# A change to a kernel

A Trainium2 kernel in Tile. Each change is traced through the code before it is run; then its result is given, and at the end why.

## The inputs

From the reference program:

~~~python
D_MODEL = 2048
BATCH = 1
SEQ = 256
DEPTH = 1
CTX_LEN = 256
GRID_W = 64
MLA_HEADS = 8
MLA_Q_RANK = 512
MLA_KV_RANK = 512
MLA_NOPE = 128
MLA_ROPE = 64
MLA_V = 128
MLA_QK = MLA_NOPE + MLA_ROPE
ROPE_BASE = 10000.0
Q_BLOCK = 128
DN_HEADS = 8
DN_DK = 128
DN_DV = 128
DN_CONV = 3
DN_CHUNK = 64
FFN_HIDDEN = 5504
FFN_CONV = 3
EPS = 1e-6
IN_SPLITS = (MLA_Q_RANK, MLA_KV_RANK, MLA_ROPE,
             DN_HEADS * DN_DK, DN_HEADS * DN_DK, DN_HEADS * DN_DV, DN_HEADS * DN_DV,
             2 * DN_HEADS, 2 * DN_HEADS, D_MODEL, D_MODEL)
IN_WIDTH = sum(IN_SPLITS)
kernel_name = 'hybrid_mla_gdn_convglu_dit'
_drawn_inputs = setup_inputs
def setup_inputs(seed: int = 0) -> dict:
    key = jax.random.key(seed)
    ks = jax.random.split(key, 32)
    L, D, H = DEPTH, D_MODEL, DN_HEADS
    f32 = jnp.float32
    def nrm(i, shape, scale):
        return jax.random.normal(ks[i], shape, f32) * scale
    def gain(i, n):
        return 1.0 + 0.01 * jax.random.normal(ks[i], (L, n), f32)
    dt = jnp.exp(jax.random.uniform(ks[20], (L, 2, H), f32, math.log(1e-3), math.log(1e-1)))
    dt_bias = dt + jnp.log(-jnp.expm1(-dt))
    a_log = jnp.log(jax.random.uniform(ks[21], (L, 2, H), f32, 1.0, 16.0))
    return {
        'x': nrm(0, (BATCH, SEQ, D), 1.0),
        'c': nrm(1, (BATCH, D), 1.0),
        'ctx': nrm(2, (BATCH, CTX_LEN, D), 1.0),
        'c_ctx': nrm(3, (D,), 1.0),
        'w_ada': nrm(4, (L, D, 6 * D), 0.5 * D ** -0.5),
        'b_ada': nrm(5, (L, 6 * D), 0.01),
        'norm_mix': gain(6, D),
        'w_in': nrm(7, (L, D, IN_WIDTH), D ** -0.5),
        'q_a_norm': gain(8, MLA_Q_RANK),
        'w_q_b': nrm(9, (L, MLA_Q_RANK, MLA_HEADS * MLA_QK), MLA_Q_RANK ** -0.5),
        'kv_a_norm': gain(10, MLA_KV_RANK),
        'w_kv_b': nrm(11, (L, MLA_KV_RANK, MLA_HEADS * (MLA_NOPE + MLA_V)), MLA_KV_RANK ** -0.5),
        'q_norm': gain(12, MLA_QK),
        'k_norm': gain(13, MLA_QK),
        'w_o_mla': nrm(14, (L, MLA_HEADS * MLA_V, D), (MLA_HEADS * MLA_V) ** -0.5),
        'dn_conv': nrm(15, (L, DN_CONV, DN_HEADS * (2 * DN_DK + DN_DV)), DN_CONV ** -0.5),
        'dn_a_log': a_log,
        'dn_dt_bias': dt_bias,
        'dn_o_norm': gain(16, DN_DV),
        'w_o_dn': nrm(17, (L, DN_HEADS * DN_DV, D), (DN_HEADS * DN_DV) ** -0.5),
        'w_out': nrm(18, (L, D, D), D ** -0.5),
        'norm_ffn': gain(19, D),
        'w_ffn_up': nrm(22, (L, D, 2 * FFN_HIDDEN), D ** -0.5),
        'ffn_conv': nrm(23, (L, FFN_CONV, FFN_HIDDEN), FFN_CONV ** -0.5),
        'w_ffn_down': nrm(24, (L, FFN_HIDDEN, D), FFN_HIDDEN ** -0.5),
    }
def setup_inputs(seed=0):
    import zlib
    import numpy as np
    out = dict(_drawn_inputs(seed))
    spreads = {}
    factors = {'ctx': 3.594,
     'b_ada': 5.844,
     'norm_mix': 8.0,
     'q_a_norm': 29.332,
     'w_q_b': 4.249,
     'kv_a_norm': 30.094,
     'q_norm': 24.539,
     'k_norm': 28.008,
     'dn_a_log': 2.811,
     'dn_o_norm': 33.951,
     'norm_ffn': 37.729}
    for name, (base, spread) in spreads.items():
        noise = np.random.default_rng([zlib.crc32(name.encode()), seed]).standard_normal(out[name].shape)
        drawn = base * np.exp(spread * noise) if base else spread * noise
        out[name] = jnp.asarray(drawn.astype(out[name].dtype))
    for name, factor in factors.items():
        out[name] = (out[name] * factor).astype(out[name].dtype)
    return out
~~~

## The kernel

This version passes the check below. Parts that the changes do not touch are left out, as marked.

~~~python
from contextlib import ExitStack
import concourse.bass as bass
import concourse.tile as tile
from concourse import mybir
from concourse.masks import make_identity
from concourse._compat import with_exitstack
F32 = mybir.dt.float32
F32R = mybir.dt.float32r
AF = mybir.ActivationFunctionType
ALU = mybir.AluOpType
AX = mybir.AxisListType
PSUM = bass.MemoryType.PSUM
DRAM = bass.MemoryType.DRAM
P = 128
D = 2048
KD = D // P
T = 256
HEADS = 8
FF = 5504
NFF = FF // P
EPS = 1e-6
NEG = -1.0e9
N1 = 3
G3 = 96 + 256 * N1
GR = 1024
GH = 512
NR = 5
NH = 6
AD = 0.55
GD0 = 2
SC = 7500
ON = 3000
CA = 3000
# ... lines 34 to 43 stand in the diff
R0 = 1.3
R1 = 1.0
ADB = 4000
SCALE = 192.0 ** -0.5
@with_exitstack
def hybrid_block(ctx: ExitStack, tc: tile.TileContext, io, dbg=None):
    nc = tc.nc
    act, dve, pool, sync = nc.scalar, nc.vector, nc.gpsimd, nc.sync
    class Ordered:
        def __init__(self, engine):
            self.engine, self.pinned = engine, False
        def __getattr__(self, name):
            f = getattr(self.engine, name)
            def issue(*a, **k):
                i = f(*a, **k)
                if self.pinned:
                    tc.keep_in_program_order(i)
                return i
            return issue
    pe, oact, odve = (Ordered(e) for e in (nc.tensor, nc.scalar, nc.vector))
    osync = Ordered(nc.sync)
    oact.pinned = odve.pinned = osync.pinned = True
    def pool_(name, bufs, side="left"):
        return tc.tile_pool(name=name, bufs=bufs, side=side, reuse_waits="tile")
    const = ctx.enter_context(pool_("const", 1))
    ad = ctx.enter_context(pool_("ad", 1))
    hp = ctx.enter_context(pool_("hp", 1))
    wr = ctx.enter_context(pool_("wr", 2))
    psm = ctx.enter_context(tc.tile_pool(name="psm", bufs=4, space=PSUM))
    psa = ctx.enter_context(tc.tile_pool(name="psa", bufs=4, space=PSUM))
    dram = ctx.enter_context(tc.tile_pool(name="dram", bufs=1, space=DRAM))
    def dump(name, ap):
        if dbg is not None and name in dbg:
            sync.dma_start(dbg[name], ap)
    ident = const.tile([P, P], F32, name="ident")
    make_identity(nc, ident)
    ones = const.tile([P, 1], F32, name="ones")
    dve.memset(ones, 1.0)
    onesr = const.tile([P, P], F32R, name="onesr")
# ... lines 83 to 97 stand in the diff
        act.copy(hi, raw)
        dve.tensor_tensor(out=lo, in0=raw, in1=hi, op=ALU.subtract)
    def raw_w(src):
        n = src.shape[1]
        raw = wr.tile([P, GR], F32, tag="raw", name="raw", bufs=NR)[:, :n]
        sync.dma_start(raw, src)
        return raw
    def load_w(src):
        g = []
        for o in range(0, src.shape[1], GR):
            raw = raw_w(src[:, o : min(o + GR, src.shape[1])])
            for i in range(0, raw.shape[1], GH):
                n = min(GH, raw.shape[1] - i)
                hi = wp.tile([P, GH], F32R, tag="whi", name="whi", bufs=NH)[:, :n]
                lo = wp.tile([P, GH], F32R, tag="wlo", name="wlo", bufs=NH)[:, :n]
                split(raw[:, i : i + n], hi, lo)
                g.append((hi, lo))
        return lambda o, m=P: tuple(w[:, o % GH : o % GH + m] for w in g[o // GH])
    def lazy_w(src):
        cur = [None, None]
        def W(o, m=P):
            if cur[0] != o // GR:
                cur[:] = o // GR, load_w(src[:, o // GR * GR : min(o // GR * GR + GR, src.shape[1])])
            return cur[1](o % GR, m)
        return W
    def mm_hl(ps, M, w, x, first, last):
        hi, lo = w
        xf = x.rearrange("p a b -> p (a b)")
        if last and not first:
            pe.matmul(ps[:M, :T], lo, x[:, 0, :], start=False, stop=False)
            pe.matmul(ps[:M, :], hi, xf, start=False, stop=True)
        else:
            pe.matmul(ps[:M, :], hi, xf, start=first, stop=False)
            pe.matmul(ps[:M, :T], lo, x[:, 0, :], start=False, stop=last)
    def col_sum(out, x, w, start=True, stop=True):
        for j in range(4):
            js = slice(32 * j, 32 * j + 32)
            pe.matmul(out[js], x[:, js], w, start=start, stop=stop)
    def rsq(pl, out, in_, n):
        pool.tensor_tensor(out=out, in0=in_, in1=half.broadcast_to([P, n]), op=ALU.pow)
    def row_diag(pl, r, n):
        rh = pl.tile([P, n], F32R, tag="rb_h", name="rb_h")
        rl = pl.tile([P, n], F32, tag="rb_l", name="rb_l")
        dve.tensor_copy(rh, r)
        dve.tensor_tensor(out=rl, in0=r, in1=rh, op=ALU.subtract)
        idb = ident.unsqueeze(1).broadcast_to([P, n, P])
        dgs = []
        for v in (rh, rl):
            dg = pl.tile([P, n, P], F32R, tag="rb_d", name="rb_d", bufs=2)
            dve.tensor_tensor(out=dg, in0=idb, in1=v.unsqueeze(2).broadcast_to([P, n, P]), op=ALU.mult)
            dgs.append(dg)
        return dgs
    def row_spread(ps, dgs, n):
        for k, dg in enumerate(dgs):
            pe.matmul(ps[:, : n * P], onesr, dg.rearrange("p a b -> p (a b)"), start=k == 0, stop=k == 1)
    def row_bcast(pl, ps, r, n):
        row_spread(ps, row_diag(pl, r, n), n)
    class Rms:
        def __init__(self, pl, K, ns):
            self.pl, self.K, self.n, self.k = pl, K, 2 * ns, 0
            self.ss = psa.tile([P, 4], F32, tag="aux", name="ss")
        def add(self, *xs):
            sq = self.pl.tile([P, 2, T], F32, tag="sq", name="sq")
            for s, x in enumerate(xs):
                act.activation(sq[:, s], x, AF.Square)
            self.add_sq(sq)
        def add_sq(self, sq):
            sqf = sq.rearrange("p a b -> p (a b)")
            for t in range(self.n):
                col_sum(self.ss[:, t : t + 1], sqf[:, t * P : (t + 1) * P], ones[:, 0:1], self.k == 0 and t == 0, self.k == self.K - 1 and t == self.n - 1)
            self.k += 1
        def finish(self, mul, out):
            n, pl = self.n, self.pl
            ms = pl.tile([P, 4], F32, tag="ms", name="ms", bufs=1)[:, :n]
            dve.tensor_scalar(out=ms, in0=self.ss[:, :n], scalar1=mul, scalar2=EPS, op0=ALU.mult, op1=ALU.add)
            rsq(pl, ms, ms, n)
            bc_ps = psa.tile([P, 512], F32, tag="aux", name="bc_ps")
            for t in range(n):
                pe.matmul(bc_ps[:, t * P : t * P + P], ms[:, t : t + 1].broadcast_to([P, P]), ident, start=True, stop=True)
            if out is not None:
                act.copy(out.rearrange("p a b -> p (a b)"), bc_ps[:, : n * P])
            return bc_ps
    def rms_bcast(pl, K, src, mul, out):
        r = Rms(pl, K, len(src(0)))
        for k in range(K):
            r.add(*src(k))
        r.finish(mul, out)
    class Side:
        def __init__(self, gen):
            self.gen, self.owed = gen, 0
        def __call__(self, ns):
            self.owed += ns
            while self.gen is not None and self.owed > 0:
                cost = next(self.gen, None)
                if cost is None:
                    self.gen = None
                else:
                    self.owed -= cost
        def finish(self):
            self(1 << 60)
    adaT = const.tile([P, 64], F32, name="adaT")
    def ada_rest():
        def load(i):
            w = wr.tile([P, GR], F32, tag="raw", name="rawa", bufs=NR)
            c, n = divmod(i, 32)
            sync.dma_start(w, io["wada2"][c, (n // 16 + c) % 2, n % 16])
            return w
        parts = ad.tile([P, 2, 16], F32, name="parts")
        half, ahead = None, load(0)
        for i in range(128):
# ... lines 208 to 218 stand in the diff
                ahead = load(i + 1)
            dve.tensor_tensor_reduce(out=w, in0=w, in1=sch, scale=1.0, scalar=0.0, op0=ALU.mult, op1=ALU.add, accum_out=parts[:, h, j : j + 1])
            if n == 31:
                cs = slice(16 * c, 16 * c + 16)
                dve.tensor_tensor(out=adaT[:, cs], in0=parts[:, 0], in1=parts[:, 1], op=ALU.add)
                dve.tensor_tensor(out=adaT[:, cs], in0=adaT[:, cs], in1=bada[:, 32 + 16 * c : 48 + 16 * c], op=ALU.add)
                ada.done = c + 1
            yield 1300
    pH = ctx.enter_context(ExitStack())
    ph = pH.enter_context(pool_("ph", 1, "right"))
    xl = hp.tile([P, KD, T], F32, tag="x16", name="xl")
    mid = ctx.enter_context(pool_("mid", 1))
    pA = ctx.enter_context(ExitStack())
    pa = pA.enter_context(pool_("pa", 1))
    pA2 = ctx.enter_context(ExitStack())
    pa2 = pA2.enter_context(pool_("pa2", 2))
    scb = pa.tile([P, 2, D], F32, name="scb")
    shs = pa.tile([P, KD, 2], F32, name="shs")
    aas = pa.tile([P, KD, 2], F32, name="aas")
    b1 = pa.tile([P, KD], F32, name="b1")
    cv = pa.tile([P, KD, 2], F32, name="cv")
    act.dma_start(cv, io["cv"])
    xc = pa.tile([P, KD, T], F32, name="xc")
    th = pa.tile([P, KD, 2], F32, name="cth")
    act.activation(th, cv, AF.Tanh, scale=0.5)
    sc = const.tile([P, KD, 2], F32, name="sc")
    dve.scalar_tensor_tensor(out=sc, in0=th, scalar=1.0, in1=cv, op0=ALU.add, op1=ALU.mult)
    dve.tensor_scalar(out=sc, in0=sc, scalar1=0.5, scalar2=None, op0=ALU.mult)
    dve.scalar_tensor_tensor(out=b1, in0=bada[:, 16:32], scalar=1.0, in1=nmix, op0=ALU.add, op1=ALU.mult)
    csf = pa.tile([P, KD, 32], F32, name="csf")
    pool.memset(csf, 0.0)
    for s in range(2):
        dve.tensor_copy(csf[:, :, s], sc[:, :, s])
    sel = pa.tile([P, 3], F32, name="sel")
    act.dma_start(sel, io["sel"])
    def spread(s, q):
        bp = psm.tile([P, 4, P], F32, tag="mm", name="scp")
        for j in range(4):
            pe.matmul(bp[:, j], sc[:, 4 * q + j, s : s + 1].broadcast_to([P, P]), ident, start=True, stop=True)
        (oact.copy if s else odve.tensor_copy)(scb[:, s, q * 512 : q * 512 + 512], bp.rearrange("p a b -> p (a b)"))
    Sc = dram.tile([2, P, GR], F32, name="Sc")
    def load_shift(p):
        raws = []
        for m in range(4):
            raws.append(wr.tile([P, GR], F32, tag="raw", name="raw", bufs=NR))
            osync.dma_start(raws[m], io["wadab"][p, m])
        return raws
    def mod_mm(raws):
        amp = psa.tile([P, T + 4], F32, tag="aux", name="amp")
        for m in range(4):
            for j in range(4):
                pe.matmul(amp[32 * j : 32 * j + 32, :T], csf[:, 4 * m + j], raws[m][:, j * T : j * T + T], start=m == 0, stop=m == 3)
        row = pa2.tile([P, T], F32, tag="row", name="row", bufs=1)
        oact.copy(row, amp[:, :T])
        return amp, row
    def mod_cols(p, scale, amp, row):
        for j in range(2):
            col_sum(amp[:, T + 2 * j : T + 2 * j + 2], row[:, j * P : (j + 1) * P], sel[:, :2])
        for j in range(2):
            k = slice(2 * p + j, 2 * p + j + 1)
            out, mul, add = (aas, nmix[:, k], b1[:, k]) if scale else (shs, 1.0, bada[:, k])
            oact.activation(out[:, 2 * p + j], amp[:, T + 2 * j : T + 2 * j + 2], AF.Identity, bias=add, scale=mul)
    def load_scale(k):
        w = pa2.tile([P, D], F32, tag="wt", name="wt", bufs=NW)
        osync.dma_start(w, io["wadas"][k])
        return w
    scm = {}
    def scale_dot(k, s):
        if s == 0:
# ... lines 288 to 295 stand in the diff
        return gr
    def first_hi(k):
        g = [pa2.tile([P, G3], F32R, tag=n, name=n) for n in ("gh", "gl")]
        oact.copy(g[0], grs[k])
        return g
    def h_prep(k, gh, gl):
        late = k and k % 2 == 0 and k // 2 in SCP
        if late:
            odve.tensor_tensor(out=gl, in0=grs.pop(k), in1=gh, op=ALU.subtract)
        for s, xs in enumerate((xl, xc)):
            odve.scalar_tensor_tensor(out=xs[:, k], in0=xs[:, k], scalar=aas[:, k, s : s + 1], in1=(bc if k else bcp)[:, s], op0=ALU.mult, op1=ALU.mult)
        if not late:
            odve.tensor_tensor(out=gl, in0=grs.pop(k), in1=gh, op=ALU.subtract)
        for s, xs in enumerate((xl, xc)):
            oact.activation(H[s][:, k, 0], xs[:, k], AF.Identity, bias=shs[:, k, s : s + 1], scale=1.0)
        for s, xs in enumerate((xl, xc)):
            odve.scalar_tensor_tensor(out=H[s][:, k, 1], in0=xs[:, k], scalar=shs[:, k, s : s + 1], in1=H[s][:, k, 0], op0=ALU.add, op1=ALU.subtract)
    def first_mm(k, gh, gl, a, b):
        for j, (o, m) in list(enumerate(FW))[a:b]:
            hi, lo = gh[:, o : o + m], gl[:, o : o + m]
            for s in range(2):
                ps = first_ps[j][:m, s * T : s * T + T]
                pe.matmul(ps, hi, H[s][:, k, 0], start=k == 0 and s == 0, stop=False)
                pe.matmul(ps, hi, H[s][:, k, 1], start=False, stop=False)
                pe.matmul(ps, lo, H[s][:, k, 0], start=False, stop=k == KD - 1 and s == 1)
    FW = [(0, 96)] + [(96 + P * j, P) for j in range(2 * N1)]
    bc = pa.tile([P, 2, T], F32, name="bc")
    wts, shifts, grs = {}, {}, {}
    def load(*what):
# ... lines 325 to 336 stand in the diff
    def square(s, e, a, b):
        x = (xl, xc)[s][:, a:b]
        if e is oact:
            e.activation(Sq[:, a:b, s], x, AF.Square)
        else:
            e.tensor_tensor(out=Sq[:, a:b, s], in0=x, in1=x, op=ALU.mult)
    def square_sum(q):
        for j in range(4):
            pe.matmul(pss[32 * j : 32 * j + 32], ones.broadcast_to([P, 32]), Sq[:, 4 * q + j].rearrange("p a b -> p (a b)"), start=q == 0, stop=q == 3)
    def scale_mm(p):
# ... lines 347 to 366 stand in the diff
    for n in range(4):
        col_sum(msp[:, n : n + 1], bcf[:, n * P : n * P + P], sel[:, 2:3])
# ... lines 369 to 387 stand in the diff
        0: "w4 w5 g4", 1: "s2 w6 g5", 2: "w7 g6 s3", 3: "g7 w8 w9", 4: "s4 w10 g8", 5: "w11 g9", 6: "g10 s5",
# ... lines 389 to 410 stand in the diff
        if k == 13:
            tc.keep_in_program_order(act.dma_start(Sc.rearrange("h p i -> p h i"), scb[:, 0].rearrange("p (h i) -> p h i", h=2)))
    pe.pinned = False
    for s in range(2):
        dump(f"h{s}", H[s].bitcast(F32))
    def gather(ps, M, out, scale=None):
        act.copy(out, ps[:M, T:])
        dve.tensor_tensor(out=out, in0=ps[:M, :T], in1=out, op=ALU.add)
    pA2.close()
    krd = mid.tile([96, 2, T], F32, tag="krd", name="krd")
    pX = ctx.enter_context(ExitStack())
    dkx = pX.enter_context(pool_("px", 1, "right")).tile([P, 2 * N1, 2, T], F32, name="dkx")
    act.copy(krd.rearrange("p a b -> p (a b)"), first_ps[0][:96])
    for j in range(2 * N1):
        dst = dkx[:, j].rearrange("p a b -> p (a b)")
        if j % 2:
            act.copy(dst, first_ps[1 + j])
        else:
            dve.tensor_copy(dst, first_ps[1 + j])
    pA.close()
    wp = ctx.enter_context(pool_("wp", 2))
    pB = ctx.enter_context(ExitStack())
    pb = pB.enter_context(pool_("pb", 1))
    def proj(src, segs, side=lambda c: None):
        W = load_w(src)
        pss = [psm.tile([P, 512], F32, tag="mm", name="mmp") for _ in segs]
        for k in range(KD):
            for ps, s in zip(pss, segs):
                mm_hl(ps, P, W(k * P), H[s][:, k], k == 0, k == KD - 1)
            side(353 * len(segs))
        return pss
    gd = mid.tile([P, 8, 16], F32, name="gd")
    EG = pb.tile([P, 4, 2, 8, 64], F32, name="EG")
    pG = ctx.enter_context(ExitStack())
    pg = pG.enter_context(pool_("pg", 1))
    pg2 = pG.enter_context(pool_("pg2", 2))
    g2 = pg.tile([96, 8, 2, 64], F32, name="g2")
    for s in range(2):
        kv = krd[64:96, s]
        act.copy(g2[64:96, 4 * s : 4 * s + 4, 0], kv.rearrange("p (s i) -> p s i", i=64))
        act.copy(g2[64:96, 4 * s : 4 * s + 4, 1], kv[:, ::-1].rearrange("p (s i) -> p s i", i=64))
    gps = psa.tile([P, 8, 32], F32, tag="aux", name="gps")
    for st in range(8):
        pe.transpose(gps[:, st], g2[64:96, st].rearrange("p a b -> p (a b)"), ident[64:96, 64:96])
    for d in range(2):
        dve.tensor_copy(gd[64 * d : 64 * d + 64], gps[64 * d : 64 * d + 64, :, 16 * d : 16 * d + 16])
    xg = pg.tile([P, 8, 8], F32, name="xg")
    dve.tensor_tensor(out=xg, in0=gd[:, :, 0:8], in1=off["dt_bias"].unsqueeze(1).broadcast_to([P, 8, 8]), op=ALU.add)
    ax = pg.tile([P, 8, 8], F32, name="ax")
    dve.scalar_tensor_tensor(out=ax, in0=xg, scalar=-1.0, in1=xg, op0=ALU.mult, op1=ALU.max)
    u = pg.tile([P, 8, 8], F32, name="ux")
    act.activation(u, ax, AF.Exp, scale=-1.0)
    u2 = pg.tile([P, 8, 8], F32, name="u2x")
    dve.tensor_scalar(out=u2, in0=u, scalar1=2.0, scalar2=None, op0=ALU.add)
    dve.reciprocal(out=u2, in_=u2)
    z = pg.tile([P, 8, 8], F32, name="zx")
    dve.tensor_tensor(out=z, in0=u, in1=u2, op=ALU.mult)
    w2 = pg.tile([P, 8, 8], F32, name="w2x")
    dve.tensor_tensor(out=w2, in0=z, in1=z, op=ALU.mult)
    pl = pg.tile([P, 8, 8], F32, name="plx")
    dve.tensor_scalar(out=pl, in0=w2, scalar1=1.0 / 15, scalar2=None, op0=ALU.mult)
    for n in (13, 11, 9, 7, 5, 3):
        dve.scalar_tensor_tensor(out=pl, in0=pl, scalar=1.0 / n, in1=w2, op0=ALU.add, op1=ALU.mult)
    dve.scalar_tensor_tensor(out=pl, in0=pl, scalar=1.0, in1=z, op0=ALU.add, op1=ALU.mult)
    dve.tensor_scalar(out=xg, in0=xg, scalar1=0.0, scalar2=None, op0=ALU.max)
    dve.scalar_tensor_tensor(out=xg, in0=pl, scalar=2.0, in1=xg, op0=ALU.mult, op1=ALU.add)
    ea = pg.tile([P, 8], F32, name="ea")
    act.activation(ea, off["a_log"], AF.Exp)
    g = pg.tile([P, 8, 8], F32, name="gx")
    dve.scalar_tensor_tensor(out=g, in0=xg, scalar=-1.0, in1=ea.unsqueeze(1).broadcast_to([P, 8, 8]), op0=ALU.mult, op1=ALU.mult)
    beta = mid.tile([P, 8, 8], F32, name="beta")
    act.activation(beta, gd[:, :, 8:16], AF.Tanh, scale=0.5)
    dve.tensor_scalar(out=beta, in0=beta, scalar1=1.0, scalar2=0.5, op0=ALU.add, op1=ALU.mult)
    gf = g.rearrange("p a b -> p (a b)")
    msk = vectors(pg, "masks", MASKS)
    m_le, m_lt, m_neg = (msk[n] for n in ("m_le", "m_lt", "m_neg"))
    cps = psa.tile([P, 4, 64], F32, tag="aux", name="cps")
    pe.matmul(cps[:, 0], m_le, gf, start=True, stop=True)
    pe.matmul(cps[:, 1], m_lt, gf, start=True, stop=True)
    for d in range(2):
# ... lines 491 to 542 left out
    dve.tensor_scalar(out=conv, in0=off["dn_conv"].rearrange("p (f w) -> p f w", w=3), scalar1=0.5, scalar2=None, op0=ALU.mult)
# ... lines 544 to 632 left out
    def head_inputs(h, side=lambda c: None):
        if h < N1:
            xs = [dkx[:, 2 * h], dkx[:, 2 * h + 1]]
        else:
            xs = []
            for w in ("wdk", "wdv"):
                pss = proj(io[w][h], (0, 1), side)
# ... lines 640 to 643 left out
        ps = proj(io["wdq"][h], (0,), side)[0]
# ... lines 645 to 650 left out
    def chains(*hs):
        for h in hs:
            yield from dn_head(h, *ins.pop(h))
    qax = dkx[:, 0:2].rearrange("p f s t -> p (f s) t")
    pe.pinned = True
    for heads, nxt in (((3, 0), (4, 1)), ((4, 1), (5, 2)), ((5, 2), (6,)), ((6,), (7,)), ((7,), ())):
        main = sum(5650 if h < N1 else 28200 for h in nxt) or 22600
# ... lines 658 to 661 left out
        for h in nxt:
            ins[h] = head_inputs(h, side)
        if not nxt:
            for f in range(4):
                gather(proj(io["wqa"][f], (0,), side)[0], P, qax[:, f])
# ... lines 667 to 696 left out
    def off_diagonal():
# ... lines 698 to 702 left out
        def load(q):
            rs = slice(4 * q, 4 * q + 4)
            uo = pi.tile([P, 4, 32], F32, tag="uo", name="uo", bufs=2)
            sync.dma_start(uo, Uo[:, :, rs].rearrange("g j r i -> (g j) r i"))
            xd = pi.tile([P, 2, 4, 32], F32, tag="xd", name="xd", bufs=2)
            for n in range(2):
                sync.dma_start(xd[:, n], Xq[2 * n, rs].rearrange("r g j c -> (g j) r c"))
            return uo, xd
        ahead = load(0)
        yield OD
        for q in range(8):
            uo, xd = ahead
            if q < 7:
                ahead = load(q + 1)
# ... lines 717 to 734 left out
    def gate_fin(ps, out, fin):
        x = pz.tile([P, T], F32, tag="zx", name="zx")
        gather(ps, P, x)
        if fin is None:
            act.activation(x, x, AF.Tanh, scale=0.5)
# ... lines 740 to 742 left out
    def gate_tiles(jobs):
        for w, f, out, fin in jobs:
            W = lazy_w(io[w][f])
# ... lines 746 to 753 left out
    dve.tensor_scalar(out=onh, in0=off["o_norm"], scalar1=0.5, scalar2=None, op0=ALU.mult)
    def z_fin(x):
        t = pz.tile([P, T], F32, tag="zx", name="zt")
        act.activation(t, x, AF.Tanh, scale=0.5)
        dve.scalar_tensor_tensor(out=x, in0=t, scalar=1.0, in1=x, op0=ALU.add, op1=ALU.mult)
        act.activation(x, x, AF.Copy, scale=onh)
# ... lines 760 to 765 left out
    rope = vectors(pc, "rope", ROPE)
# ... lines 767 to 778 left out
    dve.tensor_tensor(out=qkn, in0=off["qn_n"], in1=off["kn_n"], op=ALU.mult)
# ... lines 780 to 787 left out
    dve.tensor_scalar(out=krf[0:64], in0=krd[0:64], scalar1=off["kn_r"][0:64], scalar2=None, op0=ALU.mult)
    rp = psa.tile([64, T], F32, tag="aux", name="rp")
    pe.matmul(rp, perm[0:64, 0:64], krf[0:64, 0], start=True, stop=True)
    dve.tensor_scalar(out=perm, in0=perm, scalar1=off["qn_r"], scalar2=None, op0=ALU.mult)
# ... lines 792 to 798 left out
    for f in range(4):
        pss = proj(io["wkva"][f], (0, 1))
# ... lines 801 to 832 left out
    def mla_project(b):
        W = lazy_w(io["wkvb"][b])
# ... lines 835 to 868 left out
        def q_tile(j):
# ... lines 870 to 874 left out
            if j < 2:
                act.activation(qts[j][:, 0], qx, AF.Copy, scale=qkn)
# ... lines 877 to 895 left out
        W = lazy_w(io["wqb"][b])
        qts = [pc2.tile([P, 2, T], F32R, tag=f"qt{j}", name="qt") for j in range(3)]
        qsq = pc2.tile([P, 3, T], F32, tag="qsq", name="qsq", bufs=1)
        for _ in sc0:
# ... lines 900 to 902 left out
        for _ in sc1:
# ... lines 904 to 911 left out
        dve.scalar_tensor_tensor(out=qx, in0=qx, scalar=off["qn_r"], in1=cosT, op0=ALU.mult, op1=ALU.mult)
# ... lines 913 to 918 left out
        for t in range(2):
            for j in range(3):
                col_sum(qs[:, t], qsq[:, j, t * P : (t + 1) * P], off["pick"][:, 2 * j : 2 * j + 2], j == 0, j == 2)
# ... lines 922 to 927 left out
    def mla_attend(b):
        kts, bks, V, qts, qm = pairs.pop(b)
        PTs, sx = [], {}
        def scores(h2, t):
# ... lines 932 to 941 left out
            dve.tensor_tensor_reduce(out=s_, in0=bks[h2], in1=sps, scale=1.0, scalar=-3.0e38, op0=ALU.mult, op1=ALU.max, accum_out=mx)
            rqs = qm[:, t, h2 : h2 + 1]
            dve.tensor_scalar(out=nb, in0=mx, scalar1=rqs, scalar2=-1.0, op0=ALU.mult, op1=ALU.mult)
            act.activation(s_, s_, AF.Exp, bias=nb, scale=rqs, accum_out=sm)
            dve.reciprocal(out=sm, in_=sm)
            act.activation(s_, s_, AF.Copy, scale=sm)
# ... lines 948 to 987 left out
    for b in range(4):
        at, pr = mla_attend(b), mla_project(b + 1) if b < 3 else iter(())
        for n in range(7):
            for st in (pr, at):
# ... lines 992 to 994 left out
        for _ in at:
# ... lines 996 to 999 left out
    for _ in range(4 * GD0):
# ... lines 1001 to 1013 left out
    def branch(w, wh, f, ymat, out):
# ... lines 1015 to 1018 left out
        W = load_w(io[w][f])
# ... lines 1020 to 1025 left out
        act.activation(ox, ps[:, T:], AF.Copy, scale=0.5)
# ... lines 1027 to 1166 left out
    for c in scan():
        fill(RE * c)
        ada(ADS * c)
# ... lines 1170 to 1181 left out
    for f in range(KD):
        t2 = pd3.tile([P, T], F32, tag="t2", name="t2")
        for _ in branch("wodn", 1, f, YD, t2):
# ... lines 1185 to 1191 left out
    for f in range(KD):
        W = load_w(io["wout"][f])
# ... lines 1194 to 1196 left out
        if f % 2 == 0:
            xr = pd3.tile([P, 2, T], F32, tag="xr", name="xr")
            sync.dma_start(xr, io["xT"][:, f : f + 2])
# ... lines 1200 to 1206 left out
        ada(WO)
# ... lines 1208 to 1222 left out
    def h2_tile(k):
# ... lines 1224 to 1226 left out
        act.activation(H2[:, k, 0], h, AF.Identity, bias=sh, scale=1.0)
# ... lines 1228 to 1230 left out
    for kq in range(4):
        Ws = [load_w(io[w][f][:, kq * 512 : kq * 512 + 512]) for w, f in ffn[:4]]
# ... lines 1233 to 1245 left out
    fcv = off["ffn_conv"].rearrange("p (f w) -> p f w", w=3)
    dve.tensor_scalar(out=fcv, in0=fcv, scalar1=0.5, scalar2=None, op0=ALU.mult)
    for f in range(NFF):
        xs = []
        for w in ("wgate", "wval"):
            ps = fps.get((w, f))
            if ps is None:
                W = load_w(io[w][f])
# ... lines 1254 to 1270 left out
    for f in range(KD):
        ps = psm.tile([P, 512], F32, tag="mm", name="dps")
        W = load_w(io["wdown"][f])
# ... lines 1274 to 1278 left out
        sync.dma_start(io["out"][f], yx)
# ... lines 1280 to 1282 left out
VECS = [("norm_mix", 16), ("norm_ffn", 16), ("q_a_norm", 4), ("kv_a_norm", 4), ("b_ada", 96), ("dt_bias", 8), ("a_log", 8),
        ("dn_conv", 72),         ("qn_n", 1), ("kn_n", 1), ("qn_r", 1), ("kn_r", 1), ("pick", 6), ("o_norm", 1), ("ffn_conv", 3 * NFF)]
def host(i):
# ... lines 1286 to 1301 left out
    for p in SCP:
# ... lines 1303 to 1305 left out
    kv = [wi[:, o + P * h : o + P * h + P] for h in range(N1) for o in (2112, 3136)]
# ... lines 1307 to 1355 left out
    for n, l in (("vecs", VECS), ("masks", MASKS), ("rope", ROPE)):
        a[n] = np.ascontiguousarray(np.concatenate([v[m] for m, _ in l], 1))
    return a
def kernel(**inputs):
# ... lines 1360 to 1364 left out
    io = {n[3:]: nc.dram_tensor(n, v.shape, mybir.dt.from_np(v.dtype), kind="ExternalInput").ap() for n, v in arrays.items()}
    io["out"] = nc.dram_tensor("out_0", (KD, P, T), F32, kind="ExternalOutput").ap()
    with tile.TileContext(nc) as tc:
        hybrid_block(tc, io)
    r = run_bass_kernel_spmd(nc, [arrays], core_ids=[0])
    return np.ascontiguousarray(r.results[0]["out_0"].reshape(D, T).T)[None]
~~~

## The check

Each version is built for the chip and then run in the instruction-level simulator with its race detector on. The run must end, and the outputs must be finite and agree with the reference within bounds. A version can fail by a data race, a semaphore race, a deadlock, NaN or inf, wrong values, a read of memory that it has not written, or a refusal by the build. The simulator fills memory that was never written with NaN and refuses most reads of bytes that still belong to an earlier tile. Tile gives a tile its slot at its first write; tiles of one tag take their slots in the order in which the code first writes them, while other ready work may be reordered; a deadlock over slots is found when the kernel is built.

## Change 1, to the kernel above

~~~diff
--- before.py
+++ after.py
@@ -34,10 +34,10 @@
 CB = 2000
 CC = 7000
 RE = 1.0
-ADS = 0.3
+ADS = 0.35
 OD = 8000
 OC = 4000
-WO = 2000
+WO = 1500
 IK = 7000
 NW = 4
 SCP = (0, 2, 4, 6)
@@ -83,15 +83,15 @@
     dve.tensor_copy(onesr, ones.broadcast_to([P, P]))
     half = const.tile([P, 1], F32, name="half")
     dve.memset(half, -0.5)
-    def vectors(pl, name, names, queue=sync):
+    def vectors(pl, name, names):
         t = pl.tile([P, io[name].shape[1]], F32, name=name)
-        queue.dma_start(t, io[name])
+        sync.dma_start(t, io[name])
         pos, d = 0, {}
         for nm, n in names:
             d[nm] = t[:, pos : pos + n]
             pos += n
         return d
-    off = vectors(const, "vecs", VECS, act)
+    off = vectors(const, "vecs", VECS)
     nmix, nffn, qan, kvan = off["norm_mix"], off["norm_ffn"], off["q_a_norm"], off["kv_a_norm"]
     bada = off["b_ada"]
     def split(raw, hi, lo):
@@ -208,11 +208,11 @@
             c, n = divmod(i, 32)
             h, j = (n // 16 + c) % 2, n % 16
             if h != half:
-                for _ in range(2 if i else 0):
+                for _ in range(1 if i else 0):
                     yield 1300
                 half, sch = h, ad.tile([P, GR], F32, tag="sch", name="sch")
                 sync.dma_start(sch, Sc[h])
-                for _ in range(4):
+                for _ in range(3):
                     yield 1300
             w = ahead
             if i < 127:
@@ -288,8 +288,8 @@
             scm[k] = pa2.tile([P, 2], F32, tag="scm", name="scm")
         junk = ad.tile([P, D], mybir.dt.bfloat16, tag="sch", name="junk")
         odve.tensor_tensor_reduce(out=junk, in0=wts[k], in1=scb[:, s], scale=1.0, scalar=0.0, op0=ALU.mult, op1=ALU.add, accum_out=scm[k][:, s : s + 1])
-    def scale_fin(k):
-        oact.activation(aas[:, k], scm.pop(k), AF.Identity, bias=b1[:, k : k + 1], scale=nmix[:, k : k + 1])
+        if s:
+            odve.tensor_scalar(out=aas[:, k], in0=scm.pop(k), scalar1=nmix[:, k : k + 1], scalar2=b1[:, k : k + 1], op0=ALU.mult, op1=ALU.add)
     def load_first(k):
         gr = pa2.tile([P, G3], F32, tag="gr", name="gr", bufs=3)
         osync.dma_start(gr, io["wfirst"][k])
@@ -325,12 +325,11 @@
         for kind, n in what:
             d, f = {"w": (wts, load_scale), "s": (shifts, load_shift), "g": (grs, load_first)}[kind]
             d[n] = f(n)
-    load(("w", 0))
     for q in range(4):
         ks = slice(4 * q, 4 * q + 4)
         osync.dma_start(xl[:, ks], io["xT"][:, ks])
         osync.dma_start(xc[:, ks], io["ctxT"][:, ks])
-    load(("w", 1), ("s", 0), ("g", 0), ("g", 1), ("w", 2))
+    load(("w", 0), ("w", 1), ("s", 0), ("g", 0), ("g", 1), ("w", 2), ("w", 3), ("g", 2))
     pe.pinned = True
     pss = psa.tile([P, 512], F32, tag="aux", name="pss")
     Sq = ph.tile([P, KD, 2, T], F32, tag="h", name="sq")
@@ -347,20 +346,17 @@
         return mod_mm([wts[2 * p + m // 2][:, m % 2 * GR : m % 2 * GR + GR] for m in range(4)])
     for q in range(4):
         spread(0, q)
-    square(0, oact, 0, 4)
-    square(1, odve, 0, 4)
-    for q in range(2):
+        if q % 2:
+            square(0, oact, 2 * q - 2, 2 * q + 2)
+            square(1, odve, 2 * q - 2, 2 * q + 2)
+    for q in range(4):
+        square_sum(q)
         spread(1, q)
-    for q in range(1, 3):
-        square(0, oact, 4 * q, 4 * q + 4)
-        square(1, odve, 4 * q, 4 * q + 4)
-        square_sum(q - 1)
-        spread(1, q + 1)
-    square(0, oact, 12, 16)
-    square(1, odve, 12, 14)
-    square(1, oact, 14, 16)
-    for q in range(2, 4):
-        square_sum(q)
+        if q < 2:
+            square(0, oact, 4 * q + 8, 4 * q + 12)
+            square(1, odve, 4 * q + 8, 4 * q + 12 - 2 * q)
+        if q == 1:
+            square(1, oact, 14, 16)
     bcf = bc.rearrange("p a b -> p (a b)")
     oact.copy(bcf, pss)
     msp = psa.tile([P, 4], F32, tag="aux", name="msp")
@@ -369,19 +365,18 @@
     ms = pa2.tile([P, 4], F32, tag="ms", name="ms", bufs=1)
     odve.tensor_scalar(out=ms, in0=msp, scalar1=1.0 / D, scalar2=EPS, op0=ALU.mult, op1=ALU.add)
     rsq(pa2, ms, ms, 4)
-    later = scale_mm(0)
     bc_ps = psa.tile([P, 512], F32, tag="aux", name="bc_ps")
     for n in range(4):
         pe.matmul(bc_ps[:, n * P : n * P + P], ms[:, n : n + 1].broadcast_to([P, P]), ident, start=True, stop=True)
     bcp = bc_ps.rearrange("p (a b) -> p a b", a=2)
-    mod_cols(0, True, *later)
+    mod_cols(0, True, *scale_mm(0))
     later = mod_mm(shifts[0])
     mod_cols(0, False, *later)
     H = [hp.tile([P, KD, 2, T], F32R, tag="h", name="h0"), ph.tile([P, KD, 2, T], F32R, tag="h", name="h1")]
     hk = first_hi(0)
     h_prep(0, *hk)
     oact.copy(bc, bcp)
-    load(("s", 1), ("w", 3), ("g", 2), ("g", 3))
+    load(("s", 1), ("g", 3))
     first_ps = [(psm if j < 4 else psa).tile([P, 512], F32, tag="mm" if j < 4 else "aux", name="fp") for j in range(2 * N1 + 1)]
     dots = {0: (2, 2), 1: (3, 3), 3: (6,), 4: (6, 7), 5: (7,), 7: (10,), 8: (10, 11), 9: (11,), 11: (14,), 12: (14, 15), 13: (15,)}
     loads = {
@@ -389,22 +384,26 @@
         7: "g11 w12 w13", 8: "s6 w14 g12", 9: "w15 g13", 10: "g14 s7", 11: "g15",
     }
     for k in range(KD):
+        p, late = k // 2 + 1, k % 2 and k + 1 < KD and (k + 1) // 2 in SCP
+        if k + 1 < KD:
+            nxt = first_hi(k + 1)
+            if not late and k != 1:
+                h_prep(k + 1, *nxt)
+        at = 0 if late else 4 if k == 1 else 2
+        first_mm(k, *hk, 0, at)
         later = None
-        nxt = first_hi(k + 1) if k + 1 < KD else None
-        first_mm(k, *hk, 0, 2)
-        p = (k + 2) // 2
         if k == 1 or k % 2 == 0 and 0 < k < KD - 2:
             later = p, False, *mod_mm(shifts.pop(p))
-        elif k % 2 and k + 1 < KD and (k + 1) // 2 in SCP:
-            later = (k + 1) // 2, True, *scale_mm((k + 1) // 2)
-        first_mm(k, *hk, 2, 4)
+        elif late:
+            later = p, True, *scale_mm(p)
+        first_mm(k, *hk, at, at + 2)
         if later:
             mod_cols(*later)
-        first_mm(k, *hk, 4, 2 * N1 + 1)
+        first_mm(k, *hk, at + 2, 2 * N1 + 1)
         if k + 1 < KD:
-            if k + 1 in scm:
-                scale_fin(k + 1)
-            h_prep(k + 1, *(hk := nxt))
+            if late or k == 1:
+                h_prep(k + 1, *nxt)
+            hk = nxt
         for c in dots.get(k, ()):
             scale_dot(c, int(c in scm))
         load(*((w[0], int(w[1:])) for w in loads.get(k, "").split()))
~~~

### Trace

1. Hunks in order.
 - Constants: `ADS` 0.3→0.35, `WO` 2000→1500.
 - `vectors` loses `queue`; `vecs` loads on `sync`.
 - `ada_rest`: fewer yields around the `sch` load (2→1 and 4→3); tags `sch` and `raw`.
 - `scale_fin` is removed; its formula moves into `scale_dot` at `s == 1` on DVE, writing `aas[:, k]` from `scm`, `nmix`, `b1`.
 - Loads: w0 after x, and w3 and g2 move ahead; tags `wt` (4), `gr` (3), `raw` (5).
 - Squares, `square_sum` and `spread` are re-interleaved; `Sq`, `pss`, `mm` banks.
 - `scale_mm(0)` moves behind `bc_ps`; tags `aux` (4) and `row` (1).
 - Main loop: `h_prep(k + 1)` is usually before `first_mm(k)`; `late` and `at` are new.

2. Does any caller still pass a queue? The printed calls for `masks` and `rope` pass three arguments, and `vecs` now does too. Each table has a printed call, so the removed parameter leaves no stale use. `vecs` writes a fresh const tile with no wait ahead of it. Its readers (`b1`, `nmix`, `bada`) depend on the tile, not on the queue, so the move needs no other order.

3. Do the pacing changes leave `adaT` unwritten when it is read? The half changes fall at i = 0, 16, 48, 80, 112 (at 32, 64, 96 the half repeats). Yields go from 128+20+8=156 to 128+15+4=147. For chunk 0 there are 3 fewer yields, and the `ada(WO)` calls come after `branch`. For chunk 2 (i=95) there are 7 fewer, 9100 of cost, against at most 16·500=8000 less from `WO`. The scan gives more than before. Each chunk therefore finishes no later relative to these calls than in the version before. The lines that consume `adaT` are left out. Fewer yields also shorten the time `ahead` holds a raw slot; the order of `sch` writes and reads is unchanged.

4. New `tensor_scalar`: in0 `scm` [P,2] fp32 SBUF, scalars `nmix[:, k:k+1]` and `b1[:, k:k+1]`, both fp32 [P,1], out `aas[:, k]` [P,2]. The result is scm·nmix+b1, the same as Identity with scale and bias. Two pointer scalars must share a dtype according to the Trainium skill's Vector engine page; they do. Does the pop break `int(c in scm)`? For c=2 the dots are (2,2): first s=0 creates, then s=1 pops. For c=6: k=3 gives s=0, k=4 gives s=1. For c=14: k=11, then 12. For c=15: k=12, then 13. Each c occurs exactly twice. `scm` has two slots and at most one is live in program order. The DVE read after the accumulator write is a dependency that Tile tracks on `scm`.

5. Squares. First loop: q=1 squares 0..4, q=3 squares 4..8, both sources. Second loop: q=0 has `square_sum(0)` and then squares 8..12; q=1 has `square_sum(1)`, then source 0 12..16, source 1 12..14 on DVE and 14..16 on ACT; q=2 and q=3 sum 8..12 and 12..16. Every `Sq` block is written before its sum, and start and stop remain q=0 and q=3.

6. Can pinned queues form a cycle over `mm`? PE: spread(0,0..3), sum0, spread(1,0), sum1, spread(1,1), sum2, spread(1,2), sum3, spread(1,3). The fifth bank needs DVE's copy of spread(0,0), which is first on DVE. ACT: sq 0-4, sq 4-8, copy(1,0), sq 8-12, copy(1,1), sq 12-16, sq 14-16, copy(1,2), copy(1,3). sum2 needs sq 8-12, which waits only for spread(1,0), earlier on PE. sum3 needs squares placed after copy(1,1), and spread(1,1) is earlier on PE. Every edge goes backwards in code order, so no cycle arises.

7. `aux` order: pss, msp, bc_ps, amp(scale), amp(shift), then fp 4,5,6. The fifth tile needs pss, freed by `oact.copy(bcf, pss)` earlier. The fp tiles need three of the banks of msp, bc_ps, amp(scale) and amp(shift), all last read before the loop, bc_ps by `oact.copy(bc, bcp)`. In the loop three banks stay with fp and one serves `amp`, each drained by `mod_cols` before the next. At k=1, `at`=4, and fp 4..6 already exist from k=0. `row` with one slot: `mod_cols(0, True, ...)` reads it before `mod_mm(shifts[0])` writes the next.

8. Loads. `wt`: w0..w3 fill four slots. w4 and w5 (k=0) need w0 and w1, read by `scale_mm(0)` before the loop. w6 (k=1) needs w2, read by dots at k=0. w7 (k=2) needs dots 3 at k=1. w8 and w9 (k=3) need `scale_mm(2)` at k=3, before the load. w10 (k=4) follows dots 6; w12 and w13 (k=7) follow `scale_mm(4)`; w15 (k=9) follows dots 11. `gr`: g3 needs g0, popped by `h_prep(0)`; g4 at k=0 needs g1, popped by `h_prep(1)`; g5 at k=1 needs g2, read by `h_prep(2)` before the loads. `raw`: s1 follows `mod_mm(shifts[0])`, s2 follows its use of s1 at k=1. No load waits for a later release.

9. Is `aas` or `shs` read too early by the advanced `h_prep`?
 - k=0: `h_prep(1)` reads column 1 of both, written by the p=0 `mod_cols`, and `bc`, copied before the loop.
 - k=1: not late, excluded by `k != 1`; p=1 writes shs 2,3, then `h_prep(2)`; aas[2] came from the k=0 dots.
 - k=2: `h_prep(3)`; aas[3] from the k=1 dots.
 - k=3: late, p=2, `scale_mm(2)` writes aas 4,5, then `h_prep(4)`; shs 4,5 came at k=2.
 - k=5: `h_prep(6)` early; aas[6] finished at k=4, shs 6,7 at k=4 with p=3.
 - k=9: aas[10] at k=8, shs at k=8 with p=5.
 - k=11: late, p=6. k=13: aas[14] at k=12, shs 14 at k=12 with p=7. k=14: aas[15] at k=13.
 - k=15: no `nxt`, `late` is False, nothing indexed past 15.
 The removed `scale_fin(k + 1)` call is thus covered.

10. Loop ranges: late gives 0,0 / 0,2 / 2,7; k=1 gives 0,4 / 4,6 / 6,7; otherwise 0,2 / 2,4 / 4,7. Each covers all seven groups once. `gh` and `gl` have two slots: pair k+1 replaces pair k-1, whose last matmul was in the previous trip. `H[1]` takes the slot of `Sq` in `h_prep(0)`, after all `square_sum` calls. `H` columns k+1 are disjoint from the columns k being read.

11. No fault was found. The riskiest new access is the early `h_prep(k + 1)` reading `aas` and `shs`; it is closed by the dots and `mod_cols` calls of earlier trips or before the loop and by the `late or k == 1` branch. The remaining doubt is in the left-out consumers of `adaT`, which step 3 shows to be served no later. The forecast is a pass.

Verdict before the run: it passes the check (chance of passing: 91 in 100).

### Result

The version passed the check.

## Why change 1 passed

A near version read memory that it had not written, or went out of bounds:

~~~text
RuntimeError: Attempt to read data for sbuf tensor sq_154 (id: 35) accessed memory that's partially uninitialized
~~~

From that version to this one:

~~~diff
--- before.py
+++ after.py
@@ -356,5 +356,6 @@
             square(0, oact, 4 * q + 8, 4 * q + 12)
             square(1, odve, 4 * q + 8, 4 * q + 12 - 2 * q)
-    square(1, oact, 14, 16)
+        if q == 1:
+            square(1, oact, 14, 16)
     bcf = bc.rearrange("p a b -> p (a b)")
     oact.copy(bcf, pss)
~~~

The easiest place to break is the last block of `Sq`. In the second loop the DVE call `square(1, odve, 4 * q + 8, 4 * q + 12 - 2 * q)` covers 8 to 12 at q = 0, but only 12 to 14 at q = 1. Columns 14 and 15 of source 1 have one writer, `square(1, oact, 14, 16)`. Their reader is `square_sum(3)`, which reads `Sq[:, 4 * q + j]` for columns 12 to 15, both sources. The version that passed writes them under `if q == 1:`, two trips before that read.

The near version made the same call after the loop. Its `square_sum(3)` came earlier in program order, so no dependency could make it wait for a later write, and half of columns 14 and 15 had never been written. The message names `sq_154` as "partially uninitialized"; `square_sum(3)` is likely the reader, since the squares are the only lines that differ. The rule comes from the code and the message: a read sees only writes issued before it.

The early write adds no cycle. On ACT it follows the copy of `spread(1, 1)`, which PE issues before `square_sum(2)`. The advanced `h_prep(k + 1)` is also covered, by the dots and `mod_cols(*later)` of earlier trips, or at k=0 by the `mod_cols` calls before the loop, while `if late or k == 1:` keeps the remaining cases late.

On a chip. No chip run of this version is shown, and a pass in the simulator leaves that open.

The trace in hindsight. The forecast was right. Step 5 decided it: it lists the writer of 14..16 at q=1 before the sum of 12..16 at q=3, the order that the near version lacked. Step 6 shows that this placement closes no cycle. Step 3 rests partly on left-out lines, the body of `scan()` and the readers of `adaT`; the pass settles for this build that `adaT` was served in time. Step 11 ranks the early `h_prep` as riskiest; steps 8 and 9 close it, though the near failure lay in the squares.

To carry over. When squares or other partial writes are re-interleaved with the sums that read them, list for each sum every column range and source it reads, and find the writer issued before it, above all where a range is split between two engines.
